# A change to a kernel

A Trainium2 kernel in Tile for eight cores. Each change is traced through the code before it is run; then its result is given, and at the end why.

## The inputs

From the reference program:

~~~python
D_MODEL = 1024
BATCH = 1
SEQ = 1024
DEPTH = 1
SSD_EXPAND = 2
D_INNER = SSD_EXPAND * D_MODEL
SSD_HEAD_DIM = 64
SSD_HEADS = D_INNER // SSD_HEAD_DIM
SSD_GROUPS = 4
SSD_HEADS_PER_GROUP = SSD_HEADS // SSD_GROUPS
SSD_STATE = 128
SSD_CONV = 4
SSD_CHUNK = 128
SSD_CONV_DIM = D_INNER + 2 * SSD_GROUPS * SSD_STATE
MLA_HEADS = 16
MLA_Q_LORA = 256
MLA_KV_LORA = 128
MLA_NOPE = 64
MLA_ROPE = 32
MLA_QK_DIM = MLA_NOPE + MLA_ROPE
MLA_V_DIM = 64
MLA_WIDTH = MLA_HEADS * MLA_V_DIM
ROPE_THETA = 10000.0
ATTN_Q_BLOCK = 128
D_FF = 2816
FFN_CONV = 3
NORM_EPS = 1e-6
OFF_Z = D_INNER
OFF_XBC = OFF_Z + SSD_CONV_DIM
OFF_DT = OFF_XBC + SSD_HEADS
OFF_QA = OFF_DT + MLA_Q_LORA
OFF_KVA = OFF_QA + MLA_KV_LORA
OFF_KR = OFF_KVA + MLA_ROPE
IN_COLS = OFF_KR + 2 * D_MODEL
kernel_name = "hybrid_ssd_mla_gated_convffn"
~~~

The reference program's inputs, by name, type and shape, before any split over the cores:

~~~text
x: bfloat16 [1, 1024, 1024]
norm_mix_g: bfloat16 [1, 1024]
w_in: bfloat16 [1, 1024, 7616]
conv_ssd_w: bfloat16 [1, 4, 3072]
conv_ssd_b: bfloat16 [1, 3072]
dt_bias: bfloat16 [1, 32]
a_log: bfloat16 [1, 32]
d_skip: bfloat16 [1, 32]
ssd_norm_g: bfloat16 [1, 2048]
w_ssd_proj: bfloat16 [1, 2048, 1024]
q_a_norm_g: bfloat16 [1, 256]
w_uq: bfloat16 [1, 256, 1536]
kv_a_norm_g: bfloat16 [1, 128]
w_ukv: bfloat16 [1, 128, 2048]
q_norm_g: bfloat16 [1, 96]
k_norm_g: bfloat16 [1, 96]
w_mla_proj: bfloat16 [1, 1024, 1024]
gate_b: bfloat16 [1, 2048]
w_o: bfloat16 [1, 1024, 1024]
norm_ffn_g: bfloat16 [1, 1024]
w_up: bfloat16 [1, 1024, 5632]
conv_ffn_w: bfloat16 [1, 3, 5632]
conv_ffn_b: bfloat16 [1, 5632]
w_down: bfloat16 [1, 2816, 1024]
~~~

## The kernel

This version passes the check below.

~~~python
import ml_dtypes
import numpy as np
import concourse.bass as bass
from concourse import mybir
A = mybir.AluOpType
AF = mybir.ActivationFunctionType
BF = mybir.dt.bfloat16
F16 = mybir.dt.float16
F32 = mybir.dt.float32
AX = mybir.AxisListType
G8 = [list(range(8))]
NEG = -1.0e30
EPS = 1e-6
SCALE = 96.0 ** -0.5
def input_shard_spec():
    return {"x": (None, ("core_a", "core_b", "hbm"), None)}
def _consts():
    i = np.arange(128)
    ident = np.eye(128, dtype=np.float32)
    triu = (i[:, None] <= i[None, :]).astype(np.float32)
    slow = (i[:, None] > i[None, :]).astype(np.float32)
    mneg = np.where(i[None, :] > i[:, None], NEG, 0.0).astype(np.float32)
    mnegT = np.ascontiguousarray(mneg.T)
    ones = np.ones((128, 128), np.float32)
    return np.concatenate([ident, triu, slow, mneg, mnegT, ones, 2.0 * ident], 1).astype(ml_dtypes.bfloat16)
def _rope():
    inv = (1.0 / (np.float32(10000.0) ** (np.arange(0, 32, 2, dtype=np.float32) / np.float32(32)))).astype(np.float32)
    ang = (np.arange(1024, dtype=np.float32)[:, None] * inv[None, :]).astype(np.float32)
    cs = np.stack([np.cos(ang), np.sin(ang)], 1).astype(np.float32)
    return np.ascontiguousarray(cs.reshape(8, 128, 32).transpose(1, 0, 2).reshape(128, 256))
def _halo():
    m = np.ones((8, 128, 2), np.float32)
    m[0] = 0.0
    return m.reshape(8 * 128, 2)
def kernel(tc, ins, outs):
    nc = tc.nc
    V, S, T, GP = nc.vector, nc.scalar, nc.tensor, nc.gpsimd
    ds = bass.ds
    W = ins["w_in"][0]
    Wk = W.rearrange("(k p) n -> p k n", p=128)
    c_dram = nc.inline_tensor(_consts(), name="c_bf")
    r_dram = nc.inline_tensor(_rope(), name="c_rope")
    h_dram = nc.inline_tensor(_halo(), name="c_halo")
    with tc.sbuf_pool(name="top", bufs=1) as top:
        ps_ctx = tc.psum_pool(name="ps", bufs=1)
        ps = ps_ctx.__enter__()
        def pa(shape, dt=F32, nm="pa"):
            return ps.tile(shape, dt, name=nm, tag="a", bufs=4)
        def pw(shape, dt=F32, nm="pw"):
            return ps.tile(shape, dt, name=nm, tag="w", bufs=2)
        ring_ctx = tc.tile_pool(name="ring", bufs=9)
        ring = ring_ctx.__enter__()
        def slot(shape=(128, 8, 512), dt=BF, nm="wr"):
            return ring.tile(list(shape), dt, name=nm, tag="wr")
        ms_ctx = tc.manual_schedule()
        ms_ctx.__enter__()
        xo = top.tile([128, 1024], BF, name="xo")
        xh = top.tile([2, 1024], BF, name="xh")
        nc.sync.dma_start(out=xo[:], in_=ins["x"][0])
        eps = top.tile([128, 1], F32, name="eps")
        V.memset(eps[:], EPS)
        dum0 = top.tile([128, 1], F32, name="dum0")
        S.activation(dum0[:], eps[:], AF.Square)
        cb = top.tile([128, 896], BF, name="cb")
        nc.sync.dma_start(out=cb[:], in_=c_dram[:, :])
        ident, triu, slow = cb[:, 0:128], cb[:, 128:256], cb[:, 256:384]
        mneg, mnegT, ones, ident2 = cb[:, 384:512], cb[:, 512:640], cb[:, 640:768], cb[:, 768:896]
        pid = nc.sync.partition_id()
        grp = pid // 2
        ve = top.tile([11, 128], BF, name="ve")
        row = lambda n, r: ins[n].rearrange("o (r c) -> (o r) c", c=128)
        nc.scalar.dma_start(out=ve[0:8, :], in_=row("norm_mix_g", 8))
        nc.scalar.dma_start(out=ve[8:10, :], in_=row("q_a_norm_g", 2))
        w448 = slot(nm="w448")
        nc.sync.dma_start(out=w448[:, :, 0:448], in_=Wk[:, :, 5120:5568])
        wx = slot(nm="wx")
        nc.sync.dma_start(out=wx[:, :, 0:256], in_=Wk[:, :, ds(2048 + pid * 256, 256)])
        bcv = top.tile([128, 64 + 192 + 4], BF, name="bcv")
        xs = top.tile([128, 16], BF, name="xs")
        nc.sync.dma_start(out=xs[:], in_=ins["x"][0][126:128, :].flatten().rearrange("(p f) -> p f", p=128))
        cwt = top.tile([5, 512], BF, name="cwt")
        cw, cbias = ins["conv_ssd_w"][0], ins["conv_ssd_b"]
        for (o, n, c0) in ((0, 256, pid * 256), (256, 128, 2048 + grp * 128), (384, 128, 2560 + grp * 128)):
            nc.sync.dma_start(out=cwt[0:4, o : o + n], in_=cw[:, ds(c0, n)])
            nc.sync.dma_start(out=cwt[4:5, o : o + n], in_=cbias[:, ds(c0, n)])
        hTo = top.tile([128, 8, 130], F16, name="hTo")
        vecE = top.tile([128, 11], F32, name="vecE")
        vecC = top.tile([128, 4, 6], F32, name="vecC")
        vecL = top.tile([128, 40], F32, name="vecL")
        gbh = top.tile([128, 16], F32, name="gbh")
        vecF = top.tile([128, 4, 44], F32, name="vecF")
        ts_ = top.tile([128, 8, 130], BF, name="ts_")
        tm_ = top.tile([128, 8, 130], BF, name="tm_")
        yT = top.tile([128, 8, 2, 130], BF, name="yT")
        oT = top.tile([128, 8, 130], BF, name="oT")
        id16 = top.tile([128, 128], F16, name="id16")
        GP.tensor_copy(id16[:], ident)
        p1_ctx = tc.tile_pool(name="p1", bufs=1)
        p1 = p1_ctx.__enter__()
        pA_ctx = tc.tile_pool(name="pA", bufs=1, side="right")
        pA = pA_ctx.__enter__()
        def rsq(out, ms, shape, nm, ms2=None):
            h = p1.tile(shape, F32, name=nm + "m", tag=nm + "m")
            yi = p1.tile(shape, mybir.dt.int32, name=nm + "i", tag=nm + "i")
            t = p1.tile(shape, F32, name=nm + "t", tag=nm + "t")
            y2 = p1.tile(shape, F32, name=nm + "y", tag=nm + "y")
            if ms2 is not None:
                V.tensor_tensor(h[:], ms, ms2, A.add)
                ms = h[:]
            V.tensor_scalar(h[:], ms, 0.5, 0.5 * EPS, A.mult, A.add)
            V.tensor_scalar(yi[:], h[:].bitcast(mybir.dt.int32), -0.5, float(0x5F3759DF - 0x400000), A.mult, A.add)
            y = yi[:].bitcast(F32)
            for o in (y2[:], out):
                if shape[-1] == 1:
                    V.scalar_tensor_tensor(t[:], y, h[:], y, A.mult, A.mult)
                else:
                    V.tensor_tensor(t[:], y, y, A.mult)
                    V.tensor_tensor(t[:], t[:], h[:], A.mult)
                V.scalar_tensor_tensor(o, t[:], 1.5, y, A.subtract, A.mult)
                y = o
        junk = p1.tile([128, 1024], BF, name="junk", tag="cv", bufs=2)
        st = pA.tile([128, 8], F32, name="st")
        xn = p1.tile([128, 1024], F16, name="xn", tag="cv", bufs=2)
        S.activation(junk[:, 0:576], xo[:, 0:576], AF.Square, accum_out=st[:, 0:1], scale=1.0 / 32)
        V.tensor_tensor_reduce(junk[:, 576:1024], xo[:, 576:1024], xo[:, 576:1024], 1.0 / 1024, 0.0, A.mult, A.add, st[:, 6:7])
        nc.scalar.dma_start(out=ve[10:11, :], in_=row("kv_a_norm_g", 1))
        nc.scalar.dma_start(out=bcv[:, 0:32], in_=ins["dt_bias"][0:1, :].partition_broadcast(128))
        nc.scalar.dma_start(out=bcv[:, 32:64], in_=ins["a_log"][0:1, :].partition_broadcast(128))
        rsq(st[:, 1:2], st[:, 0:1], [128, 1], "n0", ms2=st[:, 6:7])
        V.tensor_scalar(xn[:, 0:512], xo[:, 0:512], st[:, 1:2], None, A.mult)
        V.tensor_scalar(xn[:, 512:1024], xo[:, 512:1024], st[:, 1:2], None, A.mult)
        pv = pa([128, 11], BF, "pv")
        T.transpose(pv[:], ve[:], ident[0:11, 0:11])
        V.tensor_copy(vecE[:], pv[:])
        hT = p1.tile([128, 2, 8, 4, 128], F16, name="hT", tag="big16")
        latA = slot((128, 8, 384), F16, nm="latA")
        krA = p1.tile([128, 8, 32], F32, name="krA")
        dtaA = p1.tile([128, 8, 8], F32, name="dtaA")
        xhA = p1.tile([128, 8, 16], BF, name="xhA")
        cc_ctx = tc.collective(replica_groups=G8, shared_outs=[hT[:], latA[:], krA[:], dtaA[:], yT[:], oT[:], xhA[:]], sems=8)
        cc = cc_ctx.__enter__()
        for q in range(2):
            pt = pa([128, 4, 128], F16, "ptx")
            for i in range(4):
                k = q * 4 + i
                T.transpose(pt[:, i, :], xn[:, k * 128 : (k + 1) * 128], id16[:])
            V.tensor_tensor(
                hTo[:, 4 * q : 4 * q + 4, 2:130], pt[:], vecE[:, 4 * q : 4 * q + 4].unsqueeze(2).to_broadcast([128, 4, 128]), A.mult
            )
            cc.remote_dma_broadcast_einops(
                hT[:, q], hTo[:, 4 * q : 4 * q + 4, 2:130], remote_sem=cc.sems[q], repeat="R p k t -> S p R k t"
            )
        cc.wait_inc(cc.sems[0], 16, acquire=[hT[:, 0]])
        cc.wait_inc(cc.sems[1], 16, acquire=[hT[:, 1]])
        pm = pa([128, 448], F32, "pm")
        for k in range(8):
            T.matmul(pm[:], hTo[:, k, 2:130], w448[:, k, 0:448], start=k == 0, stop=k == 7)
        dta = pA.tile([128, 8, 2, 4], F32, name="dta")
        dtr = pA.tile([128, 32], F32, name="dtr")
        dta_a = pA.tile([128, 32], F32, name="dta_a")
        an = pA.tile([128, 32], F32, name="an")
        lat = pA.tile([128, 3, 128], F16, name="lat")
        krs = p1.tile([128, 32], F32, name="krs")
        lt = pA.tile([128, 384], F16, name="lt")
        S.activation(junk[:, 0:256], pm[:, 32:288], AF.Square, accum_out=st[:, 2:3], scale=1.0 / 16)
        S.activation(junk[:, 0:128], pm[:, 288:416], AF.Square, accum_out=st[:, 3:4], scale=128.0 ** -0.5)
        rsq(st[:, 4:6], st[:, 2:4], [128, 2], "n1")
        V.tensor_scalar(lt[:, 0:256], pm[:, 32:288], st[:, 4:5], None, A.mult)
        V.tensor_scalar(lt[:, 256:384], pm[:, 288:416], st[:, 5:6], None, A.mult)
        S.activation(krs[:], pm[:, 416:448], AF.Copy)
        V.tensor_tensor(dtr[:], pm[:, 0:32], bcv[:, 0:32], A.add)
        xc = p1.tile([128, 4, 1024], BF, name="xc")
        PX = {}
        def inproj_mm(m, kh):
            for hf in range(2):
                if kh == 0:
                    PX[m, hf] = pa([128, 512], F32, "px")
                px = PX[m, hf]
                for k in range(4 * kh, 4 * kh + 4):
                    T.matmul(px[:], wx[:, k, m * 128 : (m + 1) * 128], hT[:, k // 4, 4 * hf : 4 * hf + 4, k % 4, :], start=k == 0, stop=k == 7)
        def inproj_ev(m):
            pre = pA.tile([128, 1027], BF, name="pre", tag="pre", bufs=4)
            V.memset(pre[:, 0:3], 0.0)
            for hf in range(2):
                S.activation(pre[:, 3 + 512 * hf : 515 + 512 * hf], PX[m, hf][:], AF.Copy)
            return pre
        def tap3(m, pre):
            cv = p1.tile([128, 1024], F32, name="cv", tag="cv", bufs=2)
            S.activation(cv[:], pre[:, 3:1027], AF.Identity, bias=vecC[:, m, 4:5], scale=vecC[:, m, 3:4])
            return cv
        def tap(m, k, pre, cv):
            V.scalar_tensor_tensor(cv[:], pre[:, k : k + 1024], vecC[:, m, k : k + 1], cv[:], A.mult, A.add)
        def conv(m, pre, cv):
            for k in range(3):
                tap(m, k, pre, cv)
        def csilu(m, cv):
            S.activation(xc[:, m, :], cv[:], AF.Silu)
        pvc = pa([128, 4, 6], BF, "pvc")
        for m in range(4):
            T.transpose(pvc[:, m, 0:5], cwt[:, m * 128 : (m + 1) * 128], ident[0:5, 0:5])
        V.tensor_copy(vecC[:, :, 0:5], pvc[:, :, 0:5])
        dtap = pA.tile([128, 2, 4, 128], BF, name="dtap")
        def pconv(m, pre):
            px = pw([128, 1024], F32, "pcv")
            for hf in range(2):
                for k in range(4):
                    T.matmul(px[:, 512 * hf : 512 * hf + 512], dtap[:, m - 2, k, :], pre[:, 512 * hf + k : 512 * hf + k + 512], start=k == 0, stop=k == 3)
            return px
        def psilu(m, px):
            S.activation(xc[:, m, :], px[:], AF.Silu, bias=vecC[:, m, 4:5])
        inproj_mm(0, 0)
        pl = pa([128, 3, 128], F16, "pl")
        for i in range(3):
            T.transpose(pl[:, i, :], lt[:, i * 128 : (i + 1) * 128], id16[:])
        V.tensor_tensor(lat[:], pl[:], vecE[:, 8:11].unsqueeze(2).to_broadcast([128, 3, 128]), A.mult)
        cc.remote_dma_broadcast_einops(latA[:], lat[:].rearrange("p a b -> p (a b)"), remote_sem=cc.sems[2], repeat="R p f -> S p R f")
        cc.remote_dma_broadcast_einops(krA[:], krs[:], remote_sem=cc.sems[3], repeat="R p f -> S p R f")
        inproj_mm(1, 0)
        S.activation(an[:], bcv[:, 32:64], AF.Exp)
        S.activation(dta_a[:], dtr[:], AF.Abs)
        S.activation(dta_a[:], dta_a[:], AF.Exp, scale=-1.0)
        S.activation(dta_a[:], dta_a[:], AF.Ln, bias=1.0)
        V.scalar_tensor_tensor(
            dta[:, :, 0, :], dtr[:].rearrange("p (s h) -> p s h", s=8), 0.0, dta_a[:].rearrange("p (s h) -> p s h", s=8), A.max, A.add
        )
        V.scalar_tensor_tensor(
            dta[:, :, 1, :], dta[:, :, 0, :], -1.0, an[:].rearrange("p (s h) -> p s h", s=8), A.mult, A.mult
        )
        cc.remote_dma_broadcast_einops(
            dtaA[:], dta[:].rearrange("p s a b -> p s (a b)"), remote_sem=cc.sems[4], rearrange="R p S f -> S p R f"
        )
        cc.remote_dma_broadcast_einops(xhA[:], xs[:], remote_sem=cc.sems[7], repeat="R p f -> S p R f")
        cc.wait_inc(cc.sems[2], 16, acquire=[latA[:]])
        cc.wait_inc(cc.sems[3], 16, acquire=[krA[:]])
        cc.wait_inc(cc.sems[4], 16, acquire=[dtaA[:]])
        cc.wait_inc(cc.sems[7], 16, acquire=[xhA[:]])
        for e in range(2):
            GP.tensor_tensor(
                dtap[:, e], ident.unsqueeze(1).to_broadcast([128, 4, 128]), vecC[:, 2 + e, 0:4].unsqueeze(2).to_broadcast([128, 4, 128]), A.mult
            )
        inproj_mm(0, 1)
        p0 = inproj_ev(0)
        inproj_mm(1, 1)
        q1_ = inproj_ev(1)
        order = p1.tile([1, 8], F32, name="order")
        nc.sync.dma_start(out=order[:, 0:4].bitcast(F16), in_=hT[0:1, 0, 7, 0, 0:8])
        wuq = pA.tile([128, 2, 192], BF, name="wuq")
        wukv = pA.tile([128, 256], BF, name="wukv")
        nc.sync.dma_start(out=wuq[:], in_=ins["w_uq"][0].rearrange("(k p) n -> p k n", p=128)[:, :, ds(pid * 192, 192)])
        nc.sync.dma_start(out=wukv[:], in_=ins["w_ukv"][0][:, ds(pid * 256, 256)])
        nc.sync.dma_start(out=bcv[:, 64:160], in_=ins["q_norm_g"][0:1, :].partition_broadcast(128))
        nc.sync.dma_start(out=bcv[:, 160:256], in_=ins["k_norm_g"][0:1, :].partition_broadcast(128))
        rp = top.tile([128, 8, 2, 16], F32, name="rp")
        nc.sync.dma_start(out=rp[:].rearrange("p a b c -> p (a b c)"), in_=r_dram[:, :])
        order2 = p1.tile([1, 8], F32, name="order2")
        nc.sync.dma_start(out=order2[:], in_=dtaA[0:1, 7, :])
        nc.sync.dma_start(out=wx[:, :, 256:384], in_=Wk[:, :, ds(4096 + grp * 128, 128)])
        nc.sync.dma_start(out=wx[:, :, 384:512], in_=Wk[:, :, ds(4608 + grp * 128, 128)])
        for r in range(2):
            nc.sync.dma_start(out=xh[r : r + 1, :].rearrange("r (q f) -> r q f", f=16), in_=xhA[64 * r : 64 * r + 64, ds((pid + 7) % 8, 1), :])
        wz = slot((128, 8, 256), nm="wz")
        nc.sync.dma_start(out=wz[:], in_=Wk[:, :, ds(pid * 256, 256)])
        nc.sync.dma_start(out=bcv[:, 256:260], in_=ins["d_skip"][0:1, ds(pid * 4, 4)].partition_broadcast(128))
        vl1 = top.tile([40, 128], BF, name="vl1")
        nc.sync.dma_start(out=vl1[0:16, :], in_=row("ssd_norm_g", 16))
        nc.sync.dma_start(out=vl1[16:24, :], in_=row("norm_ffn_g", 8))
        nc.sync.dma_start(out=vl1[24:40, :], in_=row("gate_b", 16))
        hm = top.tile([128, 2], F32, name="hm")
        nc.sync.dma_start(out=hm[:], in_=h_dram[ds(pid * 128, 128), :])
        vl2 = top.tile([88, 128], BF, name="vl2")
        vl3 = top.tile([88, 128], BF, name="vl3")
        cfw = ins["conv_ffn_w"][0].rearrange("k (t c) -> (k t) c", c=128)
        nc.sync.dma_start(out=vl2[:], in_=cfw[0:88, :])
        nc.sync.dma_start(out=vl3[0:44, :], in_=cfw[88:132, :])
        nc.sync.dma_start(out=vl3[44:88, :], in_=row("conv_ffn_b", 44))
        def wchunk(src):
            t = slot()
            for s in range(2):
                nc.sync.dma_start(out=t[:, s * 4 : s * 4 + 4, :], in_=src[:, s * 4 : s * 4 + 4, :])
            return t
        qa = slot((128, 8, 2, 96), F32, nm="qa")
        ka = slot((128, 8, 2, 96), F32, nm="ka")
        wg = [wchunk(Wk[:, :, 5568 + 512 * i : 5568 + 512 * (i + 1)]) for i in range(4)]
        v1 = p1.tile([128, 8, 2, 66], BF, name="v1")
        qb = pA.tile([128, 8, 2, 96], F16, name="qb")
        kb_ = pA.tile([128, 8, 2, 98], F16, name="kb_")
        GP.memset(v1[:], 1.0)
        GP.memset(kb_[:, :, :, 96:98], 32.0)
        tabs = pA.tile([128, 2, 4, 8, 16], F32, name="tabs")
        gqk = pA.tile([128, 64], F32, name="gqk")
        for e in range(1, -1, -1):
            for i, (cs, g) in enumerate(((0, 0), (1, 1), (1, 0), (0, 1))):
                o = 64 + 96 * e + 64 + 16 * g
                GP.tensor_tensor(tabs[:, e, i], rp[:, :, cs, :], bcv[:, o : o + 16].unsqueeze(1).to_broadcast([128, 8, 16]), A.mult)
        GP.tensor_tensor(gqk[:], bcv[:, 64:128], bcv[:, 160:224], A.mult)
        def qkv(R):
            pq = pa([128, 448], F32, "pq")
            for k in range(2):
                T.matmul(pq[:, 0:192], latA[:, R, k * 128 : (k + 1) * 128], wuq[:, k, :], start=k == 0, stop=k == 1)
            T.matmul(pq[:, 192:448], latA[:, R, 256:384], wukv[:], start=True, stop=True)
            kv = pq[:, 192:448].rearrange("p (h d) -> p h d", h=2)
            S.activation(qa[:, R, :, :], pq[:, 0:192].rearrange("p (h d) -> p h d", h=2), AF.Copy)
            S.activation(v1[:, R, :, 0:64], kv[:, :, 64:128], AF.Copy)
            V.tensor_copy(ka[:, R, :, 0:64], kv[:, :, 0:64])
        for h in range(2):
            GP.tensor_copy(ka[:, :, h, 64:96], krA[:])
        kro = pA.tile([128, 8, 32], F32, name="kro")
        qro = pA.tile([128, 8, 2, 32], F32, name="qro")
        ta = pA.tile([128, 8, 2, 16], F32, name="ta")
        tb = pA.tile([128, 8, 2, 16], F32, name="tb")
        ssq = p1.tile([128, 2, 16], F32, name="ssq")
        rr = p1.tile([128, 2, 16], F32, name="rr")
        def krope():
            for (o, i1, i2, op) in ((0, 0, 1, A.subtract), (16, 2, 3, A.add)):
                GP.tensor_tensor(ta[:, :, 0], krA[:, :, 0:16], tabs[:, 1, i1], A.mult)
                GP.tensor_tensor(tb[:, :, 0], krA[:, :, 16:32], tabs[:, 1, i2], A.mult)
                GP.tensor_tensor(kro[:, :, o : o + 16], ta[:, :, 0], tb[:, :, 0], op)
        def qrope():
            bq = lambda i: tabs[:, 0, i].unsqueeze(2).to_broadcast([128, 8, 2, 16])
            for (o, i1, i2, op) in ((0, 0, 1, A.subtract), (16, 2, 3, A.add)):
                GP.tensor_tensor(ta[:], qa[:, :, :, 64:80], bq(i1), A.mult)
                GP.tensor_tensor(tb[:], qa[:, :, :, 80:96], bq(i2), A.mult)
                GP.tensor_tensor(qro[:, :, :, o : o + 16], ta[:], tb[:], op)
        def stats(e, src):
            for hf in range(2):
                sq = pA.tile([128, 8, 96], F32, name="sq", tag="sq", bufs=2)
                S.activation(sq[:], src[:, 4 * hf : 4 * hf + 4].rearrange("p r h d -> p (r h) d"), AF.Square, scale=96.0 ** -0.5)
                V.reduce_sum(ssq[:, e, 8 * hf : 8 * hf + 8], sq[:], axis=AX.X)
        krope()
        for R in range(8):
            qkv(R)
        qrope()
        stats(0, qa)
        stats(1, ka)
        v0 = tap3(0, p0)
        conv(0, p0, v0)
        kas = ka[:].rearrange("p r h d -> p (r h) d")
        GP.tensor_tensor(kas[:, :, 0:64], kas[:, :, 0:64], gqk[:].unsqueeze(1).to_broadcast([128, 16, 64]), A.mult)
        w1_ = tap3(1, q1_)
        ms_ctx.__exit__(None, None, None)
        ms_ctx = tc.manual_schedule(engines={mybir.EngineType.Pool, mybir.EngineType.SP, mybir.EngineType.PE})
        ms_ctx.__enter__()
        inproj_mm(2, 0)
        inproj_mm(2, 1)
        p2_ = inproj_ev(2)
        csilu(0, v0)
        inproj_mm(3, 0)
        inproj_mm(3, 1)
        rsq(rr[:], ssq[:], [128, 2, 16], "n3")
        V.tensor_scalar(rr[:, 1], rr[:, 1], SCALE, None, A.mult)
        r3 = lambda e: rr[:, e, :].unsqueeze(2)
        GP.tensor_tensor(
            qb[:].rearrange("p r h d -> p (r h) d")[:, :, 64:96], qro[:].rearrange("p r h d -> p (r h) d"), r3(0).to_broadcast([128, 16, 32]), A.mult
        )
        GP.tensor_tensor(
            kb_[:, :, :, 64:96],
            kro[:].unsqueeze(2).to_broadcast([128, 8, 2, 32]),
            rr[:, 1, :].rearrange("p (r h) -> p r h", h=2).unsqueeze(3).to_broadcast([128, 8, 2, 32]),
            A.mult,
        )
        V.tensor_tensor(
            qb[:].rearrange("p r h d -> p (r h) d")[:, :, 0:64], qa[:].rearrange("p r h d -> p (r h) d")[:, :, 0:64], r3(0).to_broadcast([128, 16, 64]), A.mult
        )
        V.tensor_tensor(kb_[:].rearrange("p r h d -> p (r h) d")[:, :, 0:64], kas[:, :, 0:64], r3(1).to_broadcast([128, 16, 64]), A.mult)
        px2 = pconv(2, p2_)
        p3_ = inproj_ev(3)
        px3 = pconv(3, p3_)
        psilu(2, px2)
        psilu(3, px3)
        qT = [p1.tile([97, 1024], F16, name="qT%d" % h) for h in range(2)]
        kT = [p1.tile([97, 1024], F16, name="kT%d" % h) for h in range(2)]
        def tpose(src, dst, h, nd, hf, eng):
            p = pa([97, 4, 128], F16, "ptq")
            for i in range(4):
                T.transpose(p[0:nd, i, :], src[:, 4 * hf + i, h, 0:nd], id16[:])
            o = dst[h][0:nd, 512 * hf : 512 * hf + 512]
            i_ = p[0:nd].rearrange("p a b -> p (a b)")
            if eng == 0:
                V.tensor_copy(o, i_)
            else:
                S.activation(o, i_, AF.Copy)
        zs = p1.tile([128, 8, 256], BF, name="zs")
        def zstep(R):
            pz = pa([128, 2, 256], F32, "pz")
            for r in range(2):
                for k in range(8):
                    T.matmul(pz[:, r, :], hT[:, k // 4, R + r, k % 4, :], wz[:, k, :], start=k == 0, stop=k == 7)
            zt = p1.tile([128, 2, 256], BF, name="zt", tag="zt", bufs=2)
            S.activation(zt[:], pz[:], AF.Tanh, scale=0.5)
            V.scalar_tensor_tensor(zs[:, R : R + 2, :], zt[:], 1.0, pz[:], A.add, A.mult)
        sth = p1.tile([2, 4], F32, name="sth")
        xhn = pA.tile([2, 1024], F16, name="xhn", tag="pre", bufs=4)
        S.activation(xhn[:], xh[:], AF.Square, accum_out=sth[:, 0:1], scale=1.0 / 32)
        rsq(sth[:, 1:2], sth[:, 0:1], [2, 1], "n2")
        V.tensor_scalar(xhn[:], xh[:], sth[:, 1:2], None, A.mult)
        conv(1, q1_, w1_)
        zstep(0)
        for h in range(2):
            tpose(qb, qT, h, 96, 0, 1)
            tpose(kb_, kT, h, 97, 0, 0)
        csilu(1, w1_)
        for h in range(2):
            tpose(qb, qT, h, 96, 1, 1)
            tpose(kb_, kT, h, 97, 1, 0)
        pth = pa([128, 8, 2], F16, "pth")
        for k in range(8):
            T.transpose(pth[:, k, :], xhn[:, k * 128 : (k + 1) * 128], id16[0:2, 0:2])
        V.tensor_tensor(hTo[:, :, 0:2], pth[:], vecE[:, 0:8].unsqueeze(2).to_broadcast([128, 8, 2]), A.mult)
        ms_ctx.__exit__(None, None, None)
        ms_ctx = tc.manual_schedule(engines={mybir.EngineType.SP, mybir.EngineType.Pool})
        ms_ctx.__enter__()
        pA_ctx.__exit__(None, None, None)
        ringB_ctx = tc.tile_pool(name="ringB", bufs=4, side="right", reuse_waits="tile")
        ringB = ringB_ctx.__enter__()
        wur = ins["w_up"][0].rearrange("(k p) n -> p k n", p=128)
        wdr = ins["w_down"][0].rearrange("(k p) n -> p k n", p=128)
        wq = []
        def upload(ch, pool):
            wu = pool.tile([128, 8, 512], BF, name="wr", tag="wr")
            nc.sync.dma_start(out=wu[:, :, 0:256], in_=wur[:, :, ch * 256 : ch * 256 + 256])
            nc.sync.dma_start(out=wu[:, :, 256:512], in_=wur[:, :, 2816 + ch * 256 : 2816 + ch * 256 + 256])
            wq.append(wu)
        mx = p1.tile([128, 2, 8], F32, name="mx")
        mq = p1.tile([128, 2, 8], F16, name="mq")
        def A1(h, j):
            nk = (j + 1) * 128
            s1 = pw([128, 1024], F32, "s1")
            for c0 in range(0, nk, 512):
                c1 = min(nk, c0 + 512)
                last = c1 == nk
                T.matmul(s1[:, c0:c1], qT[h][0:96, j * 128 : (j + 1) * 128], kT[h][0:96, c0:c1], start=True, stop=not last)
                if last:
                    T.matmul(s1[:, nk - 128 : nk], ident, mneg, start=False, stop=True)
            V.reduce_max(mx[:, h, j : j + 1], s1[:, 0:nk], axis=AX.X)
        def A2(h, hf):
            hs = slice(4 * hf, 4 * hf + 4)
            V.tensor_scalar(mq[:, h, hs], mx[:, h, hs], -1.0 / 32, None, A.mult)
            p = pa([1, 4, 128], F16, "pmq")
            for i in range(4):
                T.transpose(p[:, i, :], mq[:, h, 4 * hf + i : 4 * hf + i + 1], id16[:])
            S.activation(qT[h][96:97, 512 * hf : 512 * hf + 512], p[:].rearrange("p a b -> p (a b)"), AF.Copy)
        PT = {}
        def A3(h, hf, kb2):
            if kb2 == 0:
                if hf == 0:
                    PT[h, 0] = p1.tile([128, 4, 512], BF, name="PT0", tag="cv", bufs=2)
                elif h == 0:
                    pt1 = p1.tile([128, 2, 8, 512], BF, name="PT1", tag="big16")
                    PT[0, 1], PT[1, 1] = pt1[:, 0], pt1[:, 1]
            P = PT[h, hf]
            s2 = pw([128, 2, 512], F32, "s2")
            for e in range(2):
                kb = 2 * kb2 + e
                o = max(0, (kb - 4 * hf) * 128)
                dg = kb >= 4 * hf
                T.matmul(s2[:, e, o:512], kT[h][0:97, kb * 128 : (kb + 1) * 128], qT[h][0:97, 512 * hf + o : 512 * hf + 512], start=True, stop=not dg)
                if dg:
                    T.matmul(s2[:, e, o : o + 128], ident, mnegT, start=False, stop=True)
                    S.activation(P[:, kb, o:512], s2[:, e, o:512], AF.Exp)
            if 2 * kb2 < 4 * hf:
                S.activation(P[:, 2 * kb2 : 2 * kb2 + 2, :], s2[:], AF.Exp)
        ob = p1.tile([128, 8, 130], BF, name="ob")
        def A4(j):
            hf, jj = j // 4, j % 4
            po = pa([128, 2, 66], F32, "po")
            for h in range(2):
                for kb in range(j + 1):
                    T.matmul(po[:, h, 0:65], PT[h, hf][:, kb, jj * 128 : jj * 128 + 128], v1[:, kb, h, 0:65], start=kb == 0, stop=kb == j)
            rc = p1.tile([128, 2, 1], F32, name="rc", tag="rc", bufs=2)
            V.reciprocal(rc[:], po[:, :, 64:65])
            ot = p1.tile([128, 2, 64], BF, name="ot", tag="ot", bufs=2)
            V.tensor_tensor(ot[:], po[:, :, 0:64], rc[:].to_broadcast([128, 2, 64]), A.mult)
            return ot
        def A5(j, ot):
            pto = pa([128, 128], BF, "pto")
            T.transpose(pto[:], ot[:].rearrange("p a b -> p (a b)"), ident)
            S.activation(ob[:, j, 2:130], pto[:], AF.Copy)
            S.activation(ob[:, (j + 1) % 8, 0:2], pto[:, 126:128], AF.Copy)
        def gate(m):
            pg = pa([128, 130], F32, "pg")
            for k in range(8):
                T.matmul(pg[:], wg[m // 4][:, k, (m % 4) * 128 : (m % 4) * 128 + 128], hTo[:, k, :], start=k == 0, stop=k == 7)
            dst = ts_[:, m, :] if m < 8 else tm_[:, m - 8, :]
            S.activation(dst, pg[:], AF.Tanh, bias=gbh[:, m : m + 1], scale=0.5)
        ab = p1.tile([128, 8, 4], BF, name="ab")
        ec = p1.tile([128, 3, 8, 4], F32, name="ec")
        yb = p1.tile([128, 8, 2, 130], BF, name="yb")
        sf = p1.tile([128, 256], F32, name="sf")
        dD = p1.tile([128, 4, 128], BF, name="dD")
        dsk = p1.tile([128, 4], F32, name="dsk")
        def h4(ap):
            return ap.rearrange("p (h d) -> p h d", h=4)
        def bd(ap):
            return ap.unsqueeze(2).to_broadcast([128, 4, 64])
        D = {}
        def B0():
            GP.tensor_copy(ab[:], dtaA[:, :, 4:8])
            pc = pa([128, 3, 32], F32, "pc")
            abf = ab[:].rearrange("p a b -> p (a b)")
            T.matmul(pc[:, 0, :], triu, abf, start=True, stop=True)
            T.matmul(pc[:, 1, :], slow, abf, start=True, stop=True)
            T.matmul(pc[:, 2, :], ones, abf, start=True, stop=True)
            S.activation(ec[:].rearrange("p a b c -> p a (b c)"), pc[:], AF.Exp)
        def B1a(c):
            wt = p1.tile([128, 4, 128], BF, name="wt", tag="wt", bufs=2)
            GP.tensor_tensor(
                wt[:], triu.unsqueeze(1).to_broadcast([128, 4, 128]), dtaA[:, c, 4:8].unsqueeze(2).to_broadcast([128, 4, 128]), A.mult
            )
            D["wt", c] = wt
        def B1b(c):
            cs = slice(c * 128, (c + 1) * 128)
            pt = pa([128, 3, 128], BF, "pxt")
            for i in range(3):
                T.transpose(pt[:, i, :], xc[:, i, cs], ident)
            xbt = p1.tile([128, 3, 128], BF, name="xbt", tag="xbt", bufs=2)
            S.activation(xbt[:], pt[:], AF.Copy)
            xt = xbt[:, 0:2, :].rearrange("p a b -> p (a b)")
            xdt = p1.tile([128, 256], BF, name="xdt", tag="xdt", bufs=2)
            V.tensor_tensor(h4(xdt[:]), h4(xt), bd(dtaA[:, c, 0:4]), A.mult)
            D["x", c] = (xbt, xt, xdt)
            if c < 7:
                xde = p1.tile([128, 256], BF, name="xde", tag="xde", bufs=2)
                GP.tensor_tensor(h4(xde[:]), h4(xdt[:]), bd(ec[:, 1, c, :]), A.mult)
                D["xde", c] = xde
        def B2(c):
            cs = slice(c * 128, (c + 1) * 128)
            pseg = pa([128, 512], F32, "pseg")
            T.matmul(pseg[:], slow, D["wt", c][:].rearrange("p a b -> p (a b)"), start=True, stop=True)
            et = p1.tile([128, 4, 128], BF, name="et", tag="et", bufs=2)
            S.activation(et[:].rearrange("p a b -> p (a b)"), pseg[:], AF.Exp)
            psc = pa([128, 128], F32, "psc")
            T.matmul(psc[:], xc[:, 2, cs], xc[:, 3, cs], start=True, stop=True)
            sc = p1.tile([128, 128], BF, name="sc", tag="sc", bufs=2)
            V.tensor_tensor(sc[:], psc[:], triu, A.mult)
            mt = p1.tile([128, 4, 128], BF, name="mt", tag="mt", bufs=2)
            V.tensor_tensor(mt[:], et[:], sc[:].unsqueeze(1).to_broadcast([128, 4, 128]), A.mult)
            D["mt", c] = mt
        def B2s(c):
            if c == 7:
                return
            pst = pa([128, 256], F32, "pst")
            T.matmul(pst[:], D["x", c][0][:, 2, :], D["xde", c][:], start=True, stop=True)
            sbp = p1.tile([128, 256], BF, name="sbp", tag="sbp", bufs=2)
            if c == 0:
                V.tensor_copy(sf[:], pst[:])
            else:
                V.tensor_tensor(sf[:], sf[:], pst[:], A.add)
            GP.tensor_copy(sbp[:], sf[:])
            if c < 6:
                GP.tensor_tensor(h4(sf[:]), h4(sf[:]), bd(ec[:, 2, c + 1, :]), A.mult)
            D["s", c + 1] = sbp
        def B3(c):
            cs = slice(c * 128, (c + 1) * 128)
            _, xt, xdt = D["x", c]
            mt = D["mt", c]
            py = pa([128, 2, 256], F32, "py")
            if c > 0:
                T.matmul(py[:, 1, :], xc[:, 3, cs], D["s", c][:], start=True, stop=True)
            for h in range(4):
                hs = slice(h * 64, (h + 1) * 64)
                T.matmul(py[:, 0, hs], dD[:, h, :], xt[:, hs], start=True, stop=False)
                T.matmul(py[:, 0, hs], mt[:, h, :], xdt[:, hs], start=False, stop=True)
            yt = p1.tile([128, 256], F32, name="yt", tag="yt", bufs=2)
            if c > 0:
                V.tensor_tensor(h4(yt[:]), h4(py[:, 1, :]), bd(ec[:, 0, c, :]), A.mult)
                V.tensor_tensor(yt[:], yt[:], py[:, 0, :], A.add)
                yin = yt[:]
            else:
                yin = py[:, 0, :]
            yg = p1.tile([128, 256], BF, name="yg", tag="yg", bufs=2)
            V.scalar_tensor_tensor(yg[:], yin, 0.5, zs[:, c, :], A.mult, A.mult)
            D["yg", c] = yg
        def B4(c):
            pty = pa([128, 2, 128], BF, "pty")
            for t in range(2):
                T.transpose(pty[:, t, :], D["yg", c][:, t * 128 : (t + 1) * 128], ident)
            S.activation(yb[:, c, :, 2:130], pty[:], AF.Copy)
            S.activation(yb[:, (c + 1) % 8, :, 0:2], pty[:, :, 126:128], AF.Copy)
        pv1 = pa([128, 40], BF, "pv1")
        T.transpose(pv1[:], vl1[:], ident[0:40, 0:40])
        V.tensor_copy(vecL[:], pv1[:])
        GP.tensor_scalar(gbh[:], vecL[:, 24:40], 0.5, None, A.mult)
        pv2 = pa([128, 2, 88], BF, "pv2")
        T.transpose(pv2[:, 0, :], vl2[:], ident[0:88, 0:88])
        T.transpose(pv2[:, 1, :], vl3[:], ident[0:88, 0:88])
        V.tensor_copy(vecF[:].rearrange("p a b -> p (a b)"), pv2[:].rearrange("p a b -> p (a b)"))
        GP.tensor_copy(dsk[:], bcv[:, 256:260])
        GP.tensor_tensor(dD[:], ident.unsqueeze(1).to_broadcast([128, 4, 128]), dsk[:].unsqueeze(2).to_broadcast([128, 4, 128]), A.mult)
        wmr = ins["w_mla_proj"][0].rearrange("(k p) n -> p k n", p=128)
        wm = [wchunk(wmr[:, :, nn * 512 : nn * 512 + 512]) for nn in range(2)]
        for ch in range(4):
            upload(ch, ringB)
        wsr = ins["w_ssd_proj"][0].rearrange("(k p) n -> p k n", p=128)
        ws = [wchunk(wsr[:, kk * 8 : kk * 8 + 8, nn * 512 : nn * 512 + 512]) for kk in range(2) for nn in range(2)]
        wor = ins["w_o"][0].rearrange("(k p) n -> p k n", p=128)
        wo = [wchunk(wor[:, :, nn * 512 : nn * 512 + 512]) for nn in range(2)]
        att = []
        add = lambda f, *a: att.append((f, a))
        for i in range(4):
            add(A1, 0, i)
        add(A2, 0, 0)
        for i in range(4):
            add(A1, 1, i)
        add(A2, 1, 0)
        for i in range(4, 8):
            add(A1, 0, i)
        add(A3, 0, 0, 0)
        add(A1, 1, 4)
        add(A3, 0, 0, 1)
        add(A1, 1, 5)
        add(A2, 0, 1)
        add(A1, 1, 6)
        add(A3, 1, 0, 0)
        add(A1, 1, 7)
        add(A3, 1, 0, 1)
        add(A2, 1, 1)
        OT = {}
        def A4s(j):
            OT[j] = A4(j)
        def A5s(j):
            A5(j, OT[j])
        for i in range(4):
            add(A3, 0, 1, i)
            add(A4s, i)
            if i > 0:
                add(A5s, i - 1)
        for i in range(4):
            add(A3, 1, 1, i)
            if i == 0:
                add(A5s, 3)
        for i in range(4, 8):
            add(A4s, i)
            if i > 4:
                add(A5s, i - 1)
        add(A5s, 7)
        ssd = []
        adds = lambda f, *a: ssd.append((f, a))
        adds(B0)
        adds(B1a, 0)
        adds(B1b, 0)
        adds(B1a, 1)
        adds(B2, 0)
        for c in range(8):
            adds(B2s, c)
            if c < 7:
                adds(B1b, c + 1)
            if c < 6:
                adds(B1a, c + 2)
            adds(B3, c)
            if c < 7:
                adds(B2, c + 1)
            if c > 0:
                adds(B4, c - 1)
        adds(B4, 7)
        fill = [(gate, (m,)) for m in range(4)]
        late = [(gate, (m,)) for m in range(4, 7)]
        allw = []
        zl = [(zstep, (r,)) for r in range(2, 8, 2)]
        for lst, span, off in ((att, 0.95, 0.0), (ssd, 0.96, 0.03), (zl, 0.5, 0.02), (fill, 0.9, 0.1), (late, 0.1, 1.0)):
            n = len(lst)
            for i, s in enumerate(lst):
                allw.append((off + span * i / n, s))
        allw.sort(key=lambda t: t[0])
        if True:
            for _, (f, a) in allw:
                f(*a)
                if f is A5s and a[0] == 7:
                    cc.remote_dma_broadcast_einops(oT[:], ob[:], remote_sem=cc.sems[5], rearrange="R p S f -> S p R f")
            cc.remote_dma_broadcast_einops(
                yT[:].rearrange("p a b c -> p a (b c)"), yb[:].rearrange("p a b c -> p a (b c)"), remote_sem=cc.sems[6], rearrange="R p S f -> S p R f"
            )
            ms_ctx.__exit__(None, None, None)
            ms_ctx = tc.manual_schedule()
            ms_ctx.__enter__()
            for m in range(7, 12):
                gate(m)
            cc.wait_inc(cc.sems[5], 16, acquire=[oT[:]])
            cc.wait_inc(cc.sems[6], 16, acquire=[yT[:]])
        cc_ctx.__exit__(None, None, None)
        p1_ctx.__exit__(None, None, None)
        with tc.tile_pool(name="p2", bufs=1, reuse_waits="tile") as p2, tc.tile_pool(name="ring2", bufs=3, reuse_waits="tile") as ring2:
            def download(kk, nn, pool):
                n = min(8, 22 - kk * 8)
                t = pool.tile([128, 8, 512], BF, name="wr", tag="wr")
                nc.sync.dma_start(out=t[:, 0:n, :], in_=wdr[:, kk * 8 : kk * 8 + n, nn * 512 : nn * 512 + 512])
                return t
            ysq = p2.tile([128, 16, 130], BF, name="ysq", tag="ysq")
            m2a = p2.tile([128, 8, 130], F32, name="m2a")
            rs = p2.tile([128, 4, 130], BF, name="rs")
            lnt = p2.tile([128, 4, 130], F32, name="lnt")
            yn = p2.tile([128, 16, 130], BF, name="yn")
            mix = p2.tile([128, 8, 130], BF, name="mix")
            x1 = p2.tile([128, 8, 130], BF, name="x1")
            x1q = p2.tile([128, 8, 130], BF, name="x1q")
            h2 = p2.tile([128, 8, 130], BF, name="h2")
            r2 = p2.tile([128, 130], BF, name="r2")
            r2l = p2.tile([128, 130], F32, name="r2l")
            act = p2.tile([128, 22, 128], BF, name="act")
            yo = p2.tile([128, 1024], BF, name="yo")
            yall = p2.tile([128, 8, 1024], BF, name="yall")
            for ch in range(4, 7):
                upload(ch, ring2)
            yTf = yT[:].rearrange("p a b c -> p (a b) c")
            pss = pw([128, 2, 512], F32, "pss")
            for g in range(4):
                sl = slice(4 * g, 4 * g + 4)
                if g % 2 == 0:
                    S.activation(ysq[:, sl, :], yTf[:, sl, :], AF.Square)
                else:
                    V.tensor_tensor(ysq[:, sl, :], yTf[:, sl, :], yTf[:, sl, :], A.mult)
            for m in range(12, 16):
                gate(m)
            dum = p2.tile([128, 1], F32, name="dum")
            S.activation(dum[:], eps[:], AF.Ln)
            for g in range(4):
                for i in range(4):
                    T.matmul(pss[:, g // 2, (g % 2) * 130 : (g % 2) * 130 + 130], ones, ysq[:, 4 * g + i, :], start=i == 0, stop=i == 3)
            S.activation(lnt[:].rearrange("p (a b) c -> p a (b c)", a=2), pss[:, :, 0:260], AF.Ln, bias=eps[:], scale=1.0 / 512)
            S.activation(rs[:], lnt[:], AF.Exp, scale=-0.5)
            for k in range(16):
                V.tensor_scalar(yn[:, k, :], yTf[:, k, :], vecL[:, k : k + 1], None, A.mult)
            for m in range(8):
                pys = pa([128, 130], F32, "pym")
                for k in range(8):
                    T.matmul(pys[:], wm[m // 4][:, k, (m % 4) * 128 : (m % 4) * 128 + 128], oT[:, k, :], start=k == 0, stop=k == 7)
                if m < 4:
                    V.scalar_tensor_tensor(m2a[:, m, :], tm_[:, m, :], 1.0, pys[:], A.add, A.mult)
                else:
                    g = m - 4
                    V.tensor_tensor(
                        yn[:, 4 * g : 4 * g + 4, :], yn[:, 4 * g : 4 * g + 4, :], rs[:, g, :].unsqueeze(1).to_broadcast([128, 4, 130]), A.mult
                    )
                    V.scalar_tensor_tensor(m2a[:, m, :], tm_[:, m, :], 1.0, pys[:], A.add, A.mult)
            for m in range(8):
                nn, mc = m // 4, slice((m % 4) * 128, (m % 4) * 128 + 128)
                pys = pa([128, 130], F32, "pys")
                for k in range(16):
                    T.matmul(pys[:], ws[(k // 8) * 2 + nn][:, k % 8, mc], yn[:, k, :], start=k == 0, stop=k == 15)
                m1 = p2.tile([128, 130], F32, name="m1", tag="m1", bufs=2)
                V.scalar_tensor_tensor(m1[:], ts_[:, m, :], 1.0, pys[:], A.add, A.mult)
                GP.tensor_tensor(mix[:, m, :], m1[:], m2a[:, m, :], A.add)
            S.activation(dum[:], eps[:], AF.Sqrt)
            hu = p2.tile([128, 8, 130], BF, name="hu", tag="ysq")
            pss2 = pa([128, 130], F32, "pss2")
            for m in range(8):
                nn, mc = m // 4, slice((m % 4) * 128, (m % 4) * 128 + 128)
                px = pw([128, 130], F32, "pxo")
                T.matmul(px[:], wo[nn][:, 0, mc], mix[:, 0, :], start=True, stop=False)
                T.matmul(px[:, 2:130], xo[:, m * 128 : (m + 1) * 128], ident2, start=False, stop=False)
                T.matmul(px[:, 0:2], xh[:, m * 128 : (m + 1) * 128], ident2[0:2, 0:2], start=False, stop=False)
                for k in range(1, 8):
                    T.matmul(px[:], wo[nn][:, k, mc], mix[:, k, :], start=False, stop=k == 7)
                S.activation(x1q[:, m, :], px[:], AF.Square, scale=0.5)
                V.tensor_scalar(x1[:, m, :], px[:], 0.5, None, A.mult)
                V.tensor_scalar(hu[:, m, :], x1[:, m, :], vecL[:, 16 + m : 17 + m], None, A.mult)
                if m > 0:
                    T.matmul(pss2[:], ones, x1q[:, m - 1, :], start=m == 1, stop=False)
            T.matmul(pss2[:], ones, x1q[:, 7, :], start=False, stop=True)
            NU = 3
            def up_mm(i, src):
                wu, e = wq[i // 2], i % 2
                pu = ps2.tile([128, 2, 130], F32, name="pu", tag="u", bufs=8)
                for gv in range(2):
                    for k in range(8):
                        T.matmul(pu[:, gv, :], wu[:, k, gv * 256 + e * 128 : gv * 256 + e * 128 + 128], src[:, k, :], start=k == 0, stop=k == 7)
                return pu
            CV = {}
            def up_ev(i, u):
                cvs = []
                for gv in range(2):
                    mi = i + 22 * gv
                    cvt = p2.tile([128, 128], F32, name="cvt%d" % gv, tag="cvt%d" % gv, bufs=4)
                    S.activation(cvt[:], u[:, gv, 2:130], AF.Identity, bias=vecF[:, 3, mi : mi + 1], scale=vecF[:, 2, mi : mi + 1])
                    cvs.append(cvt)
                for tap in (1, 0):
                    for gv in range(2):
                        mi, cvt = i + 22 * gv, cvs[gv]
                        V.scalar_tensor_tensor(cvt[:], u[:, gv, tap : tap + 128], vecF[:, tap, mi : mi + 1], cvt[:], A.mult, A.add)
                CV[i] = cvs
                if i > 0:
                    up_fin(i - 1)
            def up_fin(i):
                sg = p2.tile([128, 128], F32, name="sg", tag="sg", bufs=3)
                S.activation(sg[:], CV[i][0][:], AF.Silu)
                if i == 21:
                    V.tensor_tensor(act[:, i, :], sg[:], CV[i][1][:], A.mult)
                else:
                    GP.tensor_tensor(act[:, i, :], sg[:], CV[i][1][:], A.mult)
            S.activation(r2l[:], pss2[:], AF.Sqrt, bias=eps[:], scale=1.0 / 1024)
            V.reciprocal(r2l[:], r2l[:])
            V.tensor_copy(r2[:], r2l[:])
            S.activation(dum[:], eps[:], AF.Silu)
            ps_ctx.__exit__(None, None, None)
            ps2_ctx = tc.psum_pool(name="ps2", bufs=1, reuse_waits="tile")
            ps2 = ps2_ctx.__enter__()
            PU = [up_mm(i, hu) for i in range(NU)]
            V.tensor_tensor(r2[:, 0:2], r2[:, 0:2], hm[:], A.mult)
            for q in range(2):
                V.tensor_tensor(
                    h2[:, 4 * q : 4 * q + 4, :], hu[:, 4 * q : 4 * q + 4, :], r2[:].unsqueeze(1).to_broadcast([128, 4, 130]), A.mult
                )
            ms_ctx.__exit__(None, None, None)
            for ch in range(7, 9):
                upload(ch, ring)
            wd = [download(0, 0, ring)]
            for ch in range(9, 11):
                upload(ch, ring)
            wd += [download(kk, nn, ring) for nn in range(2) for kk in range(3) if kk + nn]
            ms_ctx = tc.manual_schedule()
            ms_ctx.__enter__()
            for i in range(NU):
                u = p2.tile([128, 2, 130], F32, name="ur", tag="ur", bufs=2)
                V.tensor_tensor(u[:], PU[i][:], r2[:].unsqueeze(1).to_broadcast([128, 2, 130]), A.mult)
                up_ev(i, u)
            def down_mm(pd, o, n, k0, k1, c0=0):
                w3 = wd[3 * (o // 512) : 3 * (o // 512) + 3]
                oo = o % 512
                for k in range(k0, k1):
                    T.matmul(pd[:, c0 : c0 + n], act[:, k, :], w3[k // 8][:, k % 8, oo : oo + n], start=k == 0, stop=k == 21)
                    if k == 0:
                        for m in range(n // 128):
                            T.matmul(pd[:, c0 + m * 128 : c0 + (m + 1) * 128], x1[:, o // 128 + m, 2:130], ident, start=False, stop=False)
            for i in range(NU, 22):
                up_ev(i, up_mm(i, h2))
            up_fin(21)
            with tc.collective(replica_groups=G8, shared_outs=[yall[:]], sems=4) as cc:
                pi = 0
                for di, (po, pn, cuts) in enumerate(((0, 512, (256, 256)), (512, 384, (384,)), (896, 128, (128,)))):
                    pd = ps2.tile([128, pn], F32, name="pd%d" % di, tag="u", bufs=8)
                    down_mm(pd, po, pn, 0, 22)
                    o = po
                    for n in cuts:
                        S.activation(yo[:, o : o + n], pd[:, o - po : o - po + n], AF.Copy)
                        cc.remote_dma_broadcast_einops(
                            yall[:, :, o : o + n], yo[:, o : o + n], remote_sem=cc.sems[pi], repeat="R p f -> S p R f"
                        )
                        cc.wait_inc(cc.sems[pi], 16, acquire=[yall[:, :, o : o + n]])
                        nc.sync.dma_start(
                            out=outs[0][0].rearrange("(r p) f -> p r f", p=128)[:, :, o : o + n], in_=yall[:, :, o : o + n]
                        )
                        o += n
                        pi += 1
            ms_ctx.__exit__(None, None, None)
            ps2_ctx.__exit__(None, None, None)
        ringB_ctx.__exit__(None, None, None)
        ring_ctx.__exit__(None, None, None)
~~~

## The check

Each version is built for the chip and then run in the instruction-level simulator with its race detector on. The run must end, and the outputs must be finite and agree with the reference within bounds. A version can fail by a data race, a semaphore race, a deadlock, NaN or inf, wrong values, a read of memory that it has not written, or a refusal by the build. The simulator fills memory that was never written with NaN and refuses most reads of bytes that still belong to an earlier tile. Tile gives a tile its slot at its first write; tiles of one tag take their slots in the order in which the code first writes them, while other ready work may be reordered; a deadlock over slots is found when the kernel is built. The race detector takes semaphore waits and drains, with what follows from them, as order. Queue order serves between TensorE's matmuls and transposes, except in the row-tile case below; on another engine it does not order a compute instruction's write after an earlier compute instruction's read, whatever the distance. It also counts as data races, when nothing orders them, two engines on one PSUM bank and 32-partition quadrant, reads included; two matmuls from different row tiles of one tiling mode into one bank and quadrant; and two Pool instructions in which different Q7 cores both read or both write the same 16 partitions, the cores being counted from each operand's start partition. A wait on an engine's compute instruction covers its earlier compute instructions. Most reads of SBUF or PSUM bytes last written under another tensor's name are refused, padding included.

## Change 1, to the kernel above

~~~diff
--- before.py
+++ after.py
@@ -71,18 +71,19 @@
         row = lambda n, r: ins[n].rearrange("o (r c) -> (o r) c", c=128)
         nc.scalar.dma_start(out=ve[0:8, :], in_=row("norm_mix_g", 8))
         nc.scalar.dma_start(out=ve[8:10, :], in_=row("q_a_norm_g", 2))
+        nc.scalar.dma_start(out=ve[10:11, :], in_=row("kv_a_norm_g", 1))
         w448 = slot(nm="w448")
         nc.sync.dma_start(out=w448[:, :, 0:448], in_=Wk[:, :, 5120:5568])
         wx = slot(nm="wx")
         nc.sync.dma_start(out=wx[:, :, 0:256], in_=Wk[:, :, ds(2048 + pid * 256, 256)])
         bcv = top.tile([128, 64 + 192 + 4], BF, name="bcv")
-        xs = top.tile([128, 16], BF, name="xs")
-        nc.sync.dma_start(out=xs[:], in_=ins["x"][0][126:128, :].flatten().rearrange("(p f) -> p f", p=128))
         cwt = top.tile([5, 512], BF, name="cwt")
         cw, cbias = ins["conv_ssd_w"][0], ins["conv_ssd_b"]
         for (o, n, c0) in ((0, 256, pid * 256), (256, 128, 2048 + grp * 128), (384, 128, 2560 + grp * 128)):
             nc.sync.dma_start(out=cwt[0:4, o : o + n], in_=cw[:, ds(c0, n)])
             nc.sync.dma_start(out=cwt[4:5, o : o + n], in_=cbias[:, ds(c0, n)])
+        xs = top.tile([128, 16], BF, name="xs")
+        nc.sync.dma_start(out=xs[:], in_=ins["x"][0][126:128, :].flatten().rearrange("(p f) -> p f", p=128))
         hTo = top.tile([128, 8, 130], F16, name="hTo")
         vecE = top.tile([128, 11], F32, name="vecE")
         vecC = top.tile([128, 4, 6], F32, name="vecC")
@@ -123,7 +124,6 @@
         xn = p1.tile([128, 1024], F16, name="xn", tag="cv", bufs=2)
         S.activation(junk[:, 0:576], xo[:, 0:576], AF.Square, accum_out=st[:, 0:1], scale=1.0 / 32)
         V.tensor_tensor_reduce(junk[:, 576:1024], xo[:, 576:1024], xo[:, 576:1024], 1.0 / 1024, 0.0, A.mult, A.add, st[:, 6:7])
-        nc.scalar.dma_start(out=ve[10:11, :], in_=row("kv_a_norm_g", 1))
         nc.scalar.dma_start(out=bcv[:, 0:32], in_=ins["dt_bias"][0:1, :].partition_broadcast(128))
         nc.scalar.dma_start(out=bcv[:, 32:64], in_=ins["a_log"][0:1, :].partition_broadcast(128))
         rsq(st[:, 1:2], st[:, 0:1], [128, 1], "n0", ms2=st[:, 6:7])
@@ -195,10 +195,6 @@
                 tap(m, k, pre, cv)
         def csilu(m, cv):
             S.activation(xc[:, m, :], cv[:], AF.Silu)
-        pvc = pa([128, 4, 6], BF, "pvc")
-        for m in range(4):
-            T.transpose(pvc[:, m, 0:5], cwt[:, m * 128 : (m + 1) * 128], ident[0:5, 0:5])
-        V.tensor_copy(vecC[:, :, 0:5], pvc[:, :, 0:5])
         dtap = pA.tile([128, 2, 4, 128], BF, name="dtap")
         def pconv(m, pre):
             px = pw([128, 1024], F32, "pcv")
@@ -234,11 +230,15 @@
         cc.wait_inc(cc.sems[3], 16, acquire=[krA[:]])
         cc.wait_inc(cc.sems[4], 16, acquire=[dtaA[:]])
         cc.wait_inc(cc.sems[7], 16, acquire=[xhA[:]])
+        inproj_mm(0, 1)
+        pvc = pa([128, 4, 6], BF, "pvc")
+        for m in range(4):
+            T.transpose(pvc[:, m, 0:5], cwt[:, m * 128 : (m + 1) * 128], ident[0:5, 0:5])
+        V.tensor_copy(vecC[:, :, 0:5], pvc[:, :, 0:5])
         for e in range(2):
             GP.tensor_tensor(
                 dtap[:, e], ident.unsqueeze(1).to_broadcast([128, 4, 128]), vecC[:, 2 + e, 0:4].unsqueeze(2).to_broadcast([128, 4, 128]), A.mult
             )
-        inproj_mm(0, 1)
         p0 = inproj_ev(0)
         inproj_mm(1, 1)
         q1_ = inproj_ev(1)
@@ -393,6 +393,7 @@
         S.activation(xhn[:], xh[:], AF.Square, accum_out=sth[:, 0:1], scale=1.0 / 32)
         rsq(sth[:, 1:2], sth[:, 0:1], [2, 1], "n2")
         V.tensor_scalar(xhn[:], xh[:], sth[:, 1:2], None, A.mult)
+        GP.tensor_scalar(xh[:], xh[:], hm[0:2, 0:1], None, A.mult)
         conv(1, q1_, w1_)
         zstep(0)
         for h in range(2):
@@ -656,7 +657,7 @@
         late = [(gate, (m,)) for m in range(4, 7)]
         allw = []
         zl = [(zstep, (r,)) for r in range(2, 8, 2)]
-        for lst, span, off in ((att, 0.95, 0.0), (ssd, 0.96, 0.03), (zl, 0.5, 0.02), (fill, 0.9, 0.1), (late, 0.1, 1.0)):
+        for lst, span, off in ((att, 0.95, 0.0), (ssd, 0.96, 0.03), (zl, 0.5, 0.02), (fill, 0.9, 0.1), (late, 0.06, 0.92)):
             n = len(lst)
             for i, s in enumerate(lst):
                 allw.append((off + span * i / n, s))
@@ -710,6 +711,12 @@
                     V.tensor_tensor(ysq[:, sl, :], yTf[:, sl, :], yTf[:, sl, :], A.mult)
             for m in range(12, 16):
                 gate(m)
+            hm1 = p2.tile([128, 2], F32, name="hm1")
+            GP.tensor_scalar(hm1[:], hm[:], 1.0, None, A.subtract)
+            for t in (ts_, tm_):
+                for o in range(0, 8, 4):
+                    GP.tensor_tensor(t[:, o : o + 4, 0:2], t[:, o : o + 4, 0:2], hm[:].unsqueeze(1).to_broadcast([128, 4, 2]), A.mult)
+                    GP.tensor_tensor(t[:, o : o + 4, 0:2], t[:, o : o + 4, 0:2], hm1[:].unsqueeze(1).to_broadcast([128, 4, 2]), A.add)
             dum = p2.tile([128, 1], F32, name="dum")
             S.activation(dum[:], eps[:], AF.Ln)
             for g in range(4):
@@ -787,14 +794,13 @@
                 else:
                     GP.tensor_tensor(act[:, i, :], sg[:], CV[i][1][:], A.mult)
             S.activation(r2l[:], pss2[:], AF.Sqrt, bias=eps[:], scale=1.0 / 1024)
-            V.reciprocal(r2l[:], r2l[:])
-            V.tensor_copy(r2[:], r2l[:])
+            with nc.allow_low_precision(reason="one rounding of the norm factor to bf16"):
+                V.reciprocal(r2[:], r2l[:])
             S.activation(dum[:], eps[:], AF.Silu)
             ps_ctx.__exit__(None, None, None)
             ps2_ctx = tc.psum_pool(name="ps2", bufs=1, reuse_waits="tile")
             ps2 = ps2_ctx.__enter__()
             PU = [up_mm(i, hu) for i in range(NU)]
-            V.tensor_tensor(r2[:, 0:2], r2[:, 0:2], hm[:], A.mult)
             for q in range(2):
                 V.tensor_tensor(
                     h2[:, 4 * q : 4 * q + 4, :], hu[:, 4 * q : 4 * q + 4, :], r2[:].unsqueeze(1).to_broadcast([128, 4, 130]), A.mult
~~~

### Trace

1. The diff, in order.
 - The `ve[10:11]` DMA moves up on the Scalar queue.
 - The `xs` tile and load move behind the `cwt` loads on SP.
 - `pvc` (PSUM tag "a", bufs=4), its four transposes and the copy to `vecC` move from before `inproj_mm(0, 0)` to after `inproj_mm(0, 1)`, ahead of the `dtap` products.
 - Pool multiplies `xh` in place by `hm[0:2, 0:1]`.
 - `late` changes from span 0.1, offset 1.0 to span 0.06, offset 0.92.
 - New `hm1` in `p2`; eight Pool operations rewrite columns 0:2 of `ts_` and `tm_`.
 - `r2` comes from one reciprocal into bf16; the `hm` product on `r2[:, 0:2]` goes.

2. DMA moves. `T.transpose(pv[:], ve[:], ...)` reads all 11 rows, and all three loads still precede it under the same tile name. `xs` is read first by `cc.remote_dma_broadcast_einops(xhA[:], xs[:], ...)`, far below. Each read follows its write in the code, so Tile supplies the wait. Nothing here.

3. PSUM tag "a" around the moved `pvc`. Is a slot free? The code's first writes of the tag are: `pv`, `ptx`, `ptx`, `pm`, then PX[0,0], PX[0,1], `pl`, PX[1,0], PX[1,1], then `pvc`. The readers of `pv`, both `ptx` and `pm` come early: the copy to `vecE`, the two `hTo` products, the two Square reads and the `lt`/`krs`/`dtr` reads. Those four slots free up without `pvc`. PX[0,0], PX[0,1], `pl` and PX[1,0] then hold four slots. `pl` is released by the `lat` product, so PX[1,1] takes its slot.

4. After `inproj_mm(1, 0)` the four live tiles are therefore PX[0,0], PX[0,1], PX[1,0] and PX[1,1]. `inproj_mm(0, 1)` allocates nothing; it only runs k=4..7 into PX[0,*] and ends with stop at k=7. Live count: 4 of 4. `pvc` is a fifth tile. Before the change it stood ahead of PX[0,0] and was released by its own copy, so the count never passed 4.

5. Which instruction frees a slot for `pvc`? PX[1,*] still need `inproj_mm(1, 1)`, which stands behind the transposes on TensorE. PX[0,*] are released by `S.activation(pre[:, 3 + 512 * hf : ...], PX[m, hf][:], AF.Copy)` in `inproj_ev(0)`, printed after the transposes. This Scalar instruction sits on another queue, so its later place in the text alone is not a cycle. Its own conditions decide.

6. Conditions of that activation. It needs the finished PX[0,hf], which is available before `pvc` on TensorE, and it needs the `pre` tile. The first write of `pre` is `V.memset(pre[:, 0:3], 0.0)`, on VectorE. Tile gives the slot at that first write, so the activation has no address for `pre` until the memset has been placed, although columns 0:3 and 3:515 do not overlap.

7. Can the memset go early? `ms_ctx = tc.manual_schedule()` with no engine set is in force here; it is left only after `w1_ = tap3(1, q1_)`. VectorE therefore keeps the written order, and `V.tensor_copy(vecC[:, :, 0:5], pvc[:, :, 0:5])` now stands directly before the memset. The copy reads `pvc`, thus needs the four transposes, thus needs the `pvc` slot.

8. The chain closes: `pvc` slot ← release of PX[0,0] or PX[0,1] ← Scalar copy ← slot of `pre` ← VectorE memset ← VectorE copy to `vecC` ← transposes ← `pvc` slot. Could another tile be released? PX[1,*] need TensorE beyond the blocked transposes and then `inproj_ev(1)`, behind `inproj_ev(0)` on Scalar. No. Tag "w" is a separate pair of slots and does not help. The one escape is that the Scalar copy itself may count as the first write of `pre` when it is ready before the memset; the code writes the memset first.

9. Masking of `xh`. Both reads of the unmasked value (the Square and the `xhn` product) precede the Pool write, and the wo-stage matmuls with lhsT `xh` follow it. `hm` is a float32 [2,1] scalar in SBUF from the same start partition, legal for Pool. `hm` is loaded on SP well earlier. No cycle: the VectorE product needs only `sth` and `vecE`-independent data.

10. Gates. On core 0 `hm`=0 and `hm1`=-1: t becomes 0·t + (-1) = -1, exact in bf16, so `(t + 1)·pys` is 0 in both columns. On core 7 `hm`=1, `hm1`=0: t is unchanged. The writers, gates 0..15, all precede and the readers `m2a`, `m1` follow. Consecutive Pool instructions use the same partitions on the same cores; Tile orders the tile accesses. Core 0's halo of px is then 0 + 0 + 0 with `xh`=0, `hu` halo is 0, and r2 there is 1/sqrt(1e-6) ≈ 1000, finite. The product is 0, as the removed `hm` line gave. The first NU chunks use `PU`·r2, also 0 in the halo.

11. `late` and `r2`. Keys are 0.92, 0.94, 0.96 for gates 4, 5, 6; fill ends at 0.775. They need only `wg`, `hTo`, `gbh`, ready by then, and each holds one tag "a" slot until its Tanh. The direct bf16 reciprocal is wrapped in `allow_low_precision` and rounds once, as the copy did. `hm1` adds 8 bytes before padding; growth is small.

12. Weighing. The masks and the reciprocal give the same values. The moved `pvc` asks for a fifth slot while four tiles of the tag are live, and the way to a release leads through VectorE, behind the reader of `pvc`. That chain holds on every schedule under the full manual order, and a slot deadlock is found when the kernel is built. The forecast is a deadlock; the remaining doubt is whether `pre` could get its slot from the Scalar copy.

Verdict before the run: it deadlocks (chance of passing: 14 in 100).

### Result

The version passed the check.

## Why change 1 passed

A near version was refused by the build:

~~~text
ValueError: Not accumulating in float32! This might be a precision bug. Fix or silence `with nc.allow_low_precision(reason=...):`
~~~

From that version to this one:

~~~diff
--- before.py
+++ after.py
@@ -795,5 +795,6 @@
                     GP.tensor_tensor(act[:, i, :], sg[:], CV[i][1][:], A.mult)
             S.activation(r2l[:], pss2[:], AF.Sqrt, bias=eps[:], scale=1.0 / 1024)
-            V.reciprocal(r2[:], r2l[:])
+            with nc.allow_low_precision(reason="one rounding of the norm factor to bf16"):
+                V.reciprocal(r2[:], r2l[:])
             S.activation(dum[:], eps[:], AF.Silu)
             ps_ctx.__exit__(None, None, None)
~~~

The tightest place is the moved `pvc`. Tag "a" has `bufs=4`, and when the `pvc` transposes come up PX[0,0], PX[0,1], PX[1,0] and PX[1,1] hold all four slots. The release comes from `S.activation(pre[:, 3 + 512 * hf : 515 + 512 * hf], PX[m, hf][:], AF.Copy)`. For hf=0 it needs the sums that `inproj_mm(0, 1)` finishes, printed ahead of the transposes, and a slot of `pre`, which has `bufs=4` and no earlier tile. It writes from column 3 on; `V.memset(pre[:, 0:3], 0.0)` writes columns 0:3, so no data dependence joins them. Scalar is another queue than the Vector copy to `vecC`, so it can run first and hand its slot to `pvc`. That this write gave `pre` its slot is likely; the pass shows only that no cycle formed.

The halo is now zeroed by the `xh` product and by `ts_`/`tm_` set to -1 on core 0, so dropping the `hm` product on `r2` changes no value there.

The near version's message, "Not accumulating in float32!", fits its only differing line: `V.reciprocal(r2[:], r2l[:])` writes bf16 `r2` outside `with nc.allow_low_precision(...)`. By the message that is a builder check; the wrapper silences it, and the value is still rounded once to bf16.

On a chip. No chip run of this version is shown, and a pass in the simulator leaves that open.

The trace in hindsight. Step 6 went wrong: "the activation has no address for `pre` until the memset has been placed". It turned the text order of two writers on different engines into a dependence. Full `tc.manual_schedule()` fixes the order on each engine; it does not make Scalar's write follow Vector's write to other columns. The step itself noted that 0:3 and 3:515 do not overlap, and `pre` had free slots. Step 8 named the escape, that the Scalar copy may be the first write, and dismissed it because "the code writes the memset first"; step 12 then said that the chain holds on every schedule, though it kept the escape as a remaining doubt. Steps 3 and 4 counted the slots correctly.

Step 9 is incomplete: `xhn` has tag "pre" and is its fifth tile, so the new Pool write also waits until one of the four earlier tiles, such as `p0`, is released. The readers of `p0`, `tap3(0, p0)` and `conv(0, p0, v0)`, are printed earlier, so no cycle follows. Step 11 closed the reciprocal correctly.

To carry over. When an allocation moves behind others of a full tag, follow the releasing instruction's own engine queue and the byte ranges it writes; when that instruction is a compute instruction writing an SBUF tile, a disjoint compute write to the same tile on another engine, printed earlier, does not by itself hold it back.
